# A change to a kernel

A Trainium2 kernel in raw Bass. Each change is traced through the code before it is run; then its result is given, and at the end why.

## The inputs

From the reference program:

~~~python
D_MODEL = 1024
BATCH = 1
SEQ = 256
DEPTH = 4
DEC_BATCH = 8
DEC_SEQ = 8
PAST_LEN = 2048
PAGE_SIZE = 128
N_MIXERS = 4
EPS = 1e-6
CHUNK = 128
D_A = D_MODEL
A_GROUPS = 8
A_GDIM = D_A // A_GROUPS
POOL_WINDOWS = (2, 4, 8, 16)
POOL_GROUPS = len(POOL_WINDOWS)
POOL_GDIM = D_MODEL // POOL_GROUPS
POOL_BUF = max(POOL_WINDOWS) - 1
D_C = D_MODEL
CONV_WIDTH = 31
CONV_BUF = CONV_WIDTH - 1
GDN_HEADS = 8
GDN_DK = 128
GDN_DV = 128
GDN_CONV = 4
GDN_BUF = GDN_CONV - 1
GDN_QKV = GDN_HEADS * (2 * GDN_DK + GDN_DV)
GDN_CHUNK = 64
D_FF = 2816
FFN_CONV = 3
FFN_BUF = FFN_CONV - 1
N_A = (DEPTH + 3) // 4
N_B = (DEPTH + 2) // 4
N_C = (DEPTH + 1) // 4
N_D = DEPTH // 4
kernel_name = 'hybrid_chunkmlp_pool_conformer_gdn_step'
F32 = jnp.float32
~~~

The reference program's inputs, by name, type and shape:

~~~text
x_prompt: float32 [1, 256, 1024]
x_sample: float32 [8, 8, 1024]
state_pool: float32 [1, 8, 15, 1024]
state_conv: float32 [1, 8, 30, 1024]
state_gdn_conv: float32 [1, 8, 3, 3072]
state_gdn_S: float32 [1, 8, 8, 128, 128]
state_ffn_conv: float32 [4, 8, 2, 2816]
norm_mix_g: float32 [4, 1024]
norm_ffn_g: float32 [4, 1024]
norm_final_g: float32 [1024]
a_w_in: float32 [1, 1024, 2048]
a_b_in: float32 [1, 2048]
a_ln_g: float32 [1, 1024]
a_ln_b: float32 [1, 1024]
a_w_s: float32 [1, 8, 128, 128]
a_b_s: float32 [1, 8, 128]
a_w_out: float32 [1, 1024, 1024]
b_w_grp: float32 [1, 4, 256, 256]
b_scale: float32 [1, 1024]
c_w_pw1: float32 [1, 1024, 2048]
c_b_pw1: float32 [1, 2048]
c_w_dw: float32 [1, 31, 1024]
c_b_dw: float32 [1, 1024]
c_ln_g: float32 [1, 1024]
c_ln_b: float32 [1, 1024]
c_w_pw2: float32 [1, 1024, 1024]
c_b_pw2: float32 [1, 1024]
d_w_qkv: float32 [1, 1024, 3072]
d_w_conv: float32 [1, 4, 3072]
d_w_ab: float32 [1, 1024, 16]
d_dt_bias: float32 [1, 8]
d_a_log: float32 [1, 8]
d_w_g: float32 [1, 1024, 1024]
d_o_norm_g: float32 [1, 128]
d_w_out: float32 [1, 1024, 1024]
f_w_up: float32 [4, 1024, 5632]
f_w_dw: float32 [4, 3, 2816]
f_b_dw: float32 [4, 2816]
f_w_down: float32 [4, 2816, 1024]
~~~

## The kernel

This version passes the check below. Parts that the changes do not touch are left out, as marked.

~~~python
from contextlib import ExitStack
import concourse.bass as bass
from concourse import mybir
F32 = mybir.dt.float32
F32R = mybir.dt.float32r
ACT = mybir.ActivationFunctionType
ALU = mybir.AluOpType
P = 128
D = 1024
KT = D // P
SEQ, NB, DEC = 256, 8, 8
NT = SEQ + NB * DEC
DEPTH = 4
DFF = 2816
FT = DFF // P
PARTS = ((0, 6), (6, 11), (11, 17), (17, 22))
EPS = 1e-6
SLOTS = 4
# ... lines 19 to 22 left out
DVETAPS = tuple(CONVW - p - a for p, a in zip(PETAPS, ACTTAPS))
POOLW = (2, 4, 8, 16)
XPARTS = ((0, 2), (2, 5), (5, 8))
CHUNK = 64
CHUNKS = SEQ // CHUNK
# ... lines 28 to 33 stand in the diff
def _columns():
    at, out = 0, {}
# ... lines 36 to 50 left out
START, _u = {}, 0
for _n, _l, _c, _w in PHASES:
    START[_n, _l] = _u
# ... lines 54 to 69 left out
class Steps:
    def __init__(self, eng, sem):
        self.eng, self.sem, self.n, self.off = eng, sem, 0, 0
    def mark(self, ins):
        ins.then_inc(self.sem, 1)
        self.n += 1
    def wait(self, but=0):
        self.eng.wait_ge(self.sem, self.off + (self.n - but))
    def enter(self, b, first, per):
        self.at, self.per = self.n, per
# ... lines 80 to 86 left out
def trunk_kernel(nc, t, out, layers=DEPTH):
    ctx = ExitStack()
    with ctx:
        def sb(name, shape, dt=F32):
            return ctx.enter_context(nc.sbuf_tensor(name, shape, dt))
        def sem(name):
            return ctx.enter_context(nc.semaphore(name))
        bank = [ctx.enter_context(nc.psum_tensor(f"bank{i}", [P, 512], F32)) for i in range(8)]
        acc = bank[:4]
        stat = bank[4]
        mixb = bank[5:8]
        raw = [sb(f"raw{i}", [P, UNIT]) for i in range(SLOTS)]
# ... lines 99 to 110 left out
        GT = nc.alloc_sbuf_tensor_at("GT", [P, KT * NT], F32, offset=nc.sbuf_base - 4 * FT * NT)
# ... lines 112 to 115 left out
        R = sb("R", [P, NT])
# ... lines 117 to 132 left out
        raw_full = [sem(f"raw_full{i}") for i in range(SLOTS)]
        hi_ready, lo_ready, unit_done = sem("hi_ready"), sem("lo_ready"), sem("unit_done")
        half_ready = sem("half_ready")
        evac = sem("psum_evacuated")
# ... lines 137 to 166 left out
        conv_taps, vf_ready, gated = sem("conv_taps"), sem("vf_ready"), sem("gated")
# ... lines 168 to 170 left out
        qk_ready, qk_hist, qk_tail = sem("qk_ready"), sem("qk_history"), sem("qk_tail")
        ab_v, ab_a, ab_t = sem("ab_vector"), sem("ab_scalar"), sem("ab_tensor")
# ... lines 173 to 181 left out
        sv_done, vs_ready, vs_turned, vns_ready = sem("sv_done"), sem("vs_ready"), sem("vs_turned"), sem("vns_ready")
        vx_ready, sdec_ready, sx_done, ss_ready = sem("vx_ready"), sem("sdec_ready"), sem("sx_done"), sem("ss_ready")
# ... lines 184 to 189 stand in the diff
        y_ready, y_stored, fout, stored = sem("y_ready"), sem("y_stored"), sem("fout"), sem("stored")
        def col(name, i=0):
            at = COL[name] + i if isinstance(i, int) else i + COL[name]
            return par[:, at:at + 1] if isinstance(at, int) else par[:, bass.ds(at, 1)]
        def tile_of(buf, m, width=NT):
            return buf[:, m * width:(m + 1) * width] if isinstance(m, int) else buf[:, bass.ds(m * width, width)]
        def prompt(ap):
            return ap[:, 0:SEQ]
# ... lines 198 to 213 left out
        at = 2 * KT * NT
# ... lines 215 to 223 left out
        at = KT * (2 * NB + 1) * 15
# ... lines 225 to 257 left out
        SS = two(NB * P)
# ... lines 259 to 273 left out
        dec, QT, eg = fsil, [a[:, 0:NT] for a in ftap], tmb
# ... lines 275 to 280 left out
        AB, XG, G1, RW, RN = kh[0], kh[1], LT[0], LT[1], TT[0]
        gT, KD = TT[1], kw[0]
# ... lines 283 to 286 left out
        scr_g = nc.dram_tensor("scr_g", [HEADS, 2, NT], F32).ap()
        scr_n = nc.dram_tensor("scr_n", [2 * HEADS, NT], F32).ap()
        GDN_STORED = 18 + 1 + 2 * HEADS
        ZEROS = 9 + len(zeroed) + len(VNs)
        BETA, GC, KDEC, EG = 0, 32, 64, 96
        C_BETA, C_GC, C_KDEC, C_EG, C_BEG = (HEADS * i for i in range(5))
        def tile3(ap):
            return ap.rearrange("p (n t) -> p n t", n=3)
        def bcast(ap, n, w):
# ... lines 296 to 302 stand in the diff
        NORMS = 2 * layers
# ... lines 304 to 306 left out
        def _(sp):
# ... lines 308 to 310 left out
            def load(name, l, b, k):
# ... lines 312 to 316 left out
                if name == "b_grp":
                    sp.dma_start(raw[k][:, 0:4 * P].rearrange("p (u n) -> p u n", u=2),
                                 arr[2 * k:2 * k + 2].rearrange("u p n -> p u n")).then_inc(raw_full[k], 16)
                    return
                if name == "f_down":
                    a, z = PARTS[k][0] * P, PARTS[k][1] * P
                    src = arr[b, :, a:z] if isinstance(b, int) else \
                        arr[bass.ds(b, 1), :, a:z].rearrange("a p n -> (a p) n")
                else:
                    z, a = arr.shape[-1], 0
                    src = arr[b * 4 + k, :, :] if isinstance(b, int) else \
                        arr[bass.ds(b * 4 + k, 1), :, :].rearrange("a p n -> (a p) n")
                sp.dma_start(raw[k][:, 0:z - a], src).then_inc(raw_full[k], 16)
            def load_vg(j):
# ... lines 331 to 337 stand in the diff
                    sp.wait_ge(lo_ready, START["d_vg", 3] + 10)
                    src = t["d_vg"][4 * b + 3, :, :]
                else:
                    sp.wait_ge(late_lo, b)
                    sp.wait_ge(par_in, 16)
                    src = t["d_vg"][bass.ds(b * 4 + 3, 1), :, :].rearrange("a p n -> (a p) n")
# ... lines 344 to 349 stand in the diff
                sp.dma_start(scr_n, RN[0:2 * HEADS, 0:NT]).then_inc(rows_stored, 16)
            def gdn_state_stores(b):
                for x in range(2):
# ... lines 353 to 355 left out
                    for name, buf in (("gdn_Sp", Sst[x]), ("gdn_Ss", SS[x])):
                        dst = out[name][h] if isinstance(h, int) else \
                            out[name][bass.ds(h, 1), :, :].rearrange("a p n -> (a p) n")
                        sp.dma_start(dst, buf).then_inc(stored, 16)
            def gdn_row_loads(b):
                for x in range(2):
                    h = b * 2 + x
                    if isinstance(b, int):
                        if x == 0:
                            sp.wait_ge(rows_stored, 48)
                            sp.wait_ge(lo_ready, START["d_vg", 3] + 12)
# ... lines 367 to 377 left out
                    sp.dma_start(raw[2 + x][:, 0:2 * NT], srcs[0].partition_broadcast(P)).then_inc(rows_in[x], 16)
                    sp.dma_start(gcb[x], srcs[1].partition_broadcast(P)).then_inc(rows_in[x], 16)
                    sp.dma_start(beb[x], srcs[2].partition_broadcast(P)).then_inc(rows_in[x], 16)
            def gdn_state_loads(b):
                for x in range(2):
# ... lines 383 to 389 left out
                    sp.dma_start(SS[x], src).then_inc(states_in[x], 16)
            for name, l, n, w in phases:
# ... lines 392 to 413 left out
                if name == "d_ab":
# ... lines 415 to 417 left out
                    sp.wait_ge(unit_done, START["d_ab", 3])
# ... lines 419 to 425 left out
                if name == "d_vg":
# ... lines 427 to 434 stand in the diff
                        load_gate(b)
# ... lines 436 to 439 left out
                if name == "d_out":
                    sp.wait_ge(late_lo, 4)
                    load(name, l, 0, 1)
                    sp.wait_ge(kq_ready, HEADS)
                    sp.wait_ge(eg_ready, HEADS)
                    sp.wait_ge(diff_ready, HEADS)
                    sp.wait_ge(diffi_ready, HEADS)
# ... lines 447 to 449 left out
                    sp.wait_ge(qk_tail, 24)
# ... lines 451 to 456 left out
                if name == "f_up" and l == 2:
# ... lines 458 to 461 left out
                    for m in range(KT):
                        z = tile_of(zpad, m, CW)
                        sp.dma_start(out["conv_p"][m], z[:, SEQ:SEQ + 30]).then_inc(stored, 16)
                        sp.dma_start(out["conv_s"][m], in_pad(z, 30, DEC, 30)).then_inc(stored, 16)
# ... lines 466 to 471 left out
                if name == "f_up":
                    if l == 0:
                        sp.wait_ge(unit_done, START["f_up", 0] + 1)
# ... lines 475 to 497 left out
        def _(pool):
# ... lines 499 to 506 left out
            def split_lo(u, k, w):
                pool.wait_ge(hi_ready, u + 1)
                if not isinstance(u, int) or u >= SLOTS:
                    pool.wait_ge(unit_done, u - (SLOTS - 1))
                half = w // P // 2 * P
                pool.tensor_tensor(wlo[k][:, 0:half], raw[k][:, 0:half], whi[k][:, 0:half].bitcast(F32),
                                   ALU.subtract).then_inc(half_ready, 1)
                pool.tensor_tensor(wlo[k][:, half:w], raw[k][:, half:w], whi[k][:, half:w].bitcast(F32),
                                   ALU.subtract).then_inc(lo_ready, 1)
# ... lines 516 to 551 left out
            def head_lo(h):
                for x in range(2):
                    pool.wait_ge(h_hi, h + (htile(3, False) + x + 1))
                    pool.tensor_tensor(tile_of(Hl, h + x), hbuf[x][:, :], tile_of(Hh, h + x).bitcast(F32),
                                       ALU.subtract).then_inc(h_ready, 1)
# ... lines 557 to 562 left out
            def gate_low(b):
                pool.wait_ge(late_hi, b + 1)
                pool.tensor_tensor(wlo[1][:, :], raw[1][:, :], whi[1][:, :].bitcast(F32), ALU.subtract).then_inc(late_lo, 1)
            def gdn_pair(b, last=False):
                for x in range(2):
# ... lines 568 to 570 left out
                    pool.tensor_tensor(WQ[x][:, 0:NT], qh[x][:, 0:NT], eg[x][:, :], ALU.mult).then_inc(qe_ready, 1)
                if isinstance(b, int) and b == 0:
                    pool.wait_ge(masks_ready, 2)
                for lev in range(5):
                    n = 3 if lev < 2 else 2
                    for x in range(2):
                        if lev == 0:
                            pool.wait_ge(l_ready, b * 2 + (x + 1))
                            pool.wait_ge(tt_ready, b * 2 + (x + 1))
                        pool.tensor_tensor(LV[x][lev].rearrange("p (n t) -> p n t", n=n),
# ... lines 581 to 588 stand in the diff
                        h = b * 2 + x
                        pool.wait_ge(nd_ready, h + 1)
                        pool.tensor_tensor(dec[x][:, 0:NT], mstrict[:, 0:NT], ndif[x], ALU.subtract).then_inc(diff_ready, 1)
                        pool.wait_ge(qt_ready, h + 1)
                        pool.tensor_tensor(deci[x], mincl[:, 0:NT], ndif[x], ALU.subtract).then_inc(diffi_ready, 1)
                    gate_low(b + 1)
                for x in range(2):
                    h = b * 2 + x
                    pool.wait_ge(sv_done, h + 1)
                    last = sampled(eg[x][:, SEQ:NT])[:, :, DEC - 1:DEC].to_broadcast([P, NB, P])
                    pool.tensor_tensor(sampled(SS[x]), sampled(SS[x]), last, ALU.mult).then_inc(sdec_ready, 1)
                for x in range(2):
                    h = b * 2 + x
                    pool.wait_ge(vns_ready, h + 1)
                    if isinstance(b, int) and h == 0:
                        pool.wait_ge(mseq_ready, 1)
                    pool.tensor_tensor(sampled(VX[x][:, 0:512], NB // 2), bcast(VNs[x], NB // 2, P),
                                       mseq[:, 0:NB // 2].rearrange("p (b t) -> p b t", t=1).to_broadcast([P, NB // 2, P]),
# ... lines 607 to 612 stand in the diff
                n, o = B[0:64, BANDN:BANDO], B[0:120, BANDO:BW]
                G.mark(pool.memset(B[:, 16:BW], 1.0 / w))
                G.mark(pool.tensor_copy(B[:, 0:16], par[:, COL["inv"] + 16 * g:COL["inv"] + 16 * g + 16]))
                G.wait()
                G.mark(pool.affine_select(out=x, in_=x, compare_op=ALU.is_ge, fill=0.0, base=0,
                                          pattern=[[1, P + 16]], channel_multiplier=-1))
                G.mark(pool.affine_select(out=y, in_=y, compare_op=ALU.is_ge, fill=0.0, base=0,
                                          pattern=[[1, P]], channel_multiplier=-1))
                n3, o3 = sampled(n), sampled(o)
# ... lines 622 to 625 left out
                G.wait()
# ... lines 627 to 632 left out
                pool.affine_select(out=o3, in_=o3, compare_op=ALU.is_ge, fill=0.0, base=14,
                                   pattern=[[15, NB], [0, DEC]], channel_multiplier=-1).then_inc(band_ready, 1)
                G.wait()
                G.mark(pool.affine_select(out=n3, in_=n3, compare_op=ALU.is_ge, fill=0.0, base=w - 1,
                                          pattern=[[-DEC, NB], [-1, DEC]], channel_multiplier=1))
                pool.tensor_tensor(x[:, 0:P], x[:, 0:P], ident[:, :], ALU.subtract).then_inc(band_ready, 1)
                pool.tensor_tensor(y, y, ident[:, :], ALU.subtract).then_inc(band_ready, 1)
                G.wait()
                pool.tensor_tensor(n, n, ident[0:64, 0:64], ALU.subtract).then_inc(band_ready, 1)
            def pool_copies(m):
                x, new = tile_of(Gf, m), pnew[:, m * 135:(m + 1) * 135]
                pool.wait_ge(g_hi, 2 * KT + m + 1)
                pool.tensor_copy(new[:, 0:15], x[:, SEQ - 15:SEQ]).then_inc(pool_copied, 1)
# ... lines 646 to 659 left out
            for name, l, n, w in phases:
                u0, first = START[name, l], 0
                if name == "a_in":
                    pool.wait_ge(half_ready, 2)
                    pool.wait_ge(lo_ready, 2)
                    for k in range(2, 8):
                        split_lo(k, k % 4, w)
                    first = 2
                    pool.wait_ge(mix_in, 48)
                    for ap, width in ((wsT, 128), (wbd, 64)):
                        v = ap.rearrange("p (g i) -> p g i", i=width)
                        pool.affine_select(out=v, in_=v, compare_op=ALU.is_ge, fill=0.0, base=0,
# ... lines 672 to 680 stand in the diff
                    pool.tensor_tensor(mseq[:, 0:NB // 2], mseq[:, 0:NB // 2], mseq[:, NB // 2:NB], ALU.add).then_inc(mseq_ready, 1)
                    scaled_keys(0)
                    gdn_pair(0)
                    with pool.Fori(1, 3) as b:
# ... lines 685 to 750 left out
        def _(pe):
# ... lines 752 to 942 left out
            if layers > 2:
                u0 = START["c_pw1", 2]
                def glu_units(m):
                    for v in range(2):
# ... lines 947 to 949 left out
                        else:
                            pe.wait_ge(evac, u - 1)
# ... lines 952 to 993 left out
                for m in range(3, KT):
                    pe.wait_ge(evac, u0 + m - 2)
                    unit(u0 + m, m % 4, Hh, Hl, acc[m % 4][:, 0:NT], range(KT))
                ffn(2)
            if layers > 3:
                u0 = START["d_ab", 3]
                pe.wait_ge(evac, u0 - 4)
# ... lines 1001 to 1015 left out
                for k in range(4):
                    pe.wait_ge(evac, u0 - 4 if k < 3 else u0)
# ... lines 1018 to 1025 left out
                for k in range(12):
# ... lines 1027 to 1029 left out
                    if k == 4:
                        pe.wait_ge(consts, ZEROS)
                        pe.wait_ge(ab_v, G_READY)
                        turn(mixb[2], G1).then_inc(ab_t, 1)
                    if k == 5:
                        pe.wait_ge(ab_a, GT_READY)
                        for c in range(3):
# ... lines 1037 to 1047 stand in the diff
                pe.wait_ge(ab_a, COLS_READY)
# ... lines 1049 to 1055 stand in the diff
                    def T(ap, c, w=P):
                        return ap[:, c * P:c * P + w]
                    def gate(a, z):
                        if a == 0:
                            pe.wait_ge(late_hi, b + 1)
                            pe.wait_ge(late_lo, b + 1)
                        for i in range(a, z):
                            kt, part = i // 3, i % 3
                            w = (whi[1], whi[1], wlo[1])[part][:, kt * P:(kt + 1) * P]
                            ins = nc.tensor.matmul(bank[5][:, 0:NT], w, tile_of((Gh, Gl, Gh)[part], kt),
                                                   start=i == 0, stop=i == 3 * KT - 1)
                        if z == 3 * KT:
                            ins.then_inc(late_done, 1)
# ... lines 1069 to 1086 left out
                    for x in range(2):
                        h = b * 2 + x
# ... lines 1089 to 1099 stand in the diff
                        if lev == 0:
                            pe.wait_ge(t_ready, b * 2 + (x + 1))
# ... lines 1102 to 1124 left out
                            ins = nc.tensor.matmul(T(bank[4 * x + 2], c), T(Bm[x], c), T(TT[x], c), start=True, stop=True)
                        ins.then_inc(tb_done, 1)
# ... lines 1127 to 1133 stand in the diff
                                keys_by_queries(1, bank[6])
                            if lev < 4:
                                change(lev, x)
# ... lines 1137 to 1143 stand in the diff
                        pe.wait_ge(qt_ready, b * 2 + (x + 1))
                        for c in T3:
# ... lines 1146 to 1216 left out
                u0, h0 = START["d_out", 3], htile(3, False)
# ... lines 1218 to 1222 left out
                for m in range(4, KT):
                    pe.wait_ge(evac, u0 + m - 2)
# ... lines 1225 to 1243 left out
        def _(act):
# ... lines 1245 to 1453 left out
            if layers > 2:
                u0 = START["c_pw1", 2]
                for m in range(KT):
# ... lines 1457 to 1469 left out
                    nc.scalar.activation(rep[:, 0:32, :], overlapped(z), ACT.Copy).then_inc(rep_ready, 1)
# ... lines 1471 to 1485 left out
                nc.scalar.activation(sd[:, :], acc[3][:, 0:NT], ACT.Sqrt, scale=1.0 / D, bias=eps[:, 0:1]).then_inc(ln_std, 1)
# ... lines 1487 to 1496 left out
            if layers > 3:
# ... lines 1498 to 1504 left out
                def qk_history(n, st, i):
                    nc.scalar.activation(in_pad(fpad[i], 3, 0, 3), sampled(tile_of(fst, st, 24)),
                                         ACT.Copy).then_inc(qk_hist, 1)
                def qk_body(b, first=False, last=False):
                    for k in range(4):
                        n, i = b * 4 + k, k % 2
                        st = b * 6 + (k // 2 * 3 + k % 2)
# ... lines 1512 to 1523 left out
                        nc.scalar.activation(sample(tile_of(qk, n)), rest, ACT.Silu).then_inc(qk_ready, 1)
                        new = tile_of(fnew, st, 27).rearrange("p (b t) -> p b t", b=NB + 1)
                        nc.scalar.activation(new, tails(fpad[i], 3), ACT.Copy).then_inc(qk_tail, 1)
# ... lines 1527 to 1536 left out
                qk_body(3, last=True)
                u0 = START["d_vg", 3]
                def gate_high(b):
                    act.wait_ge(late_in, b * 16 + 16)
                    if isinstance(b, int) and b == 0:
                        act.wait_ge(unit_done, START["d_vg", 3] + 10)
                    else:
                        act.wait_ge(late_done, b)
# ... lines 1545 to 1555 stand in the diff
                        square(15, 1)
                    act.wait_ge(conv_taps, n + 1)
                    separate(h)
                    at = padded_at(3)
                    rest = ftq[x][:, at:at + NB * 11].rearrange("p (b t) -> p b t", b=NB)[:, :, 0:DEC]
                    nc.scalar.activation(prompt(tile_of(VT, h)), ftq[x][:, 0:SEQ], ACT.Silu)
# ... lines 1562 to 1606 stand in the diff
                        dst = dec[k % 2][:, 0:NT] if k < 2 else deci[k % 2]
                        nc.scalar.activation(dst, dst, ACT.Exp).then_inc(decay_ready, 1)
                def growth(b):
                    for x in range(2):
                        act.wait_ge(rows_in[x], b * 48 + 48)
                        nc.scalar.activation(eg[x][:, :], gcb[x], ACT.Exp).then_inc(eg_ready, 1)
                def values(b):
                    for x in range(2):
                        separate(b)
# ... lines 1616 to 1621 stand in the diff
                nc.scalar.activation(mlev[5], mixb[0][:, 0:P], ACT.Copy).then_inc(masks_ready, 1)
                decays(0)
                def gdn_pair(b, last=False):
# ... lines 1625 to 1635 left out
                    for x in range(2):
                        act.wait_ge(t_turned, b * 2 + (x + 1))
                        nc.scalar.activation(Tm[x], bank[4 * x][:, 0:TW], ACT.Copy).then_inc(t_ready, 1)
                        if x == 0:
                            values_scaled(0)
                    for lev in range(5):
                        w = (3 if lev < 2 else 2) * P
                        for x in range(2):
                            act.wait_ge(lt_done, b * 10 + (2 * lev + x + 1))
                            nc.scalar.activation(Bm[x][:, 0:w], bank[4 * x][:, 0:w], ACT.Copy).then_inc(b_ready, 1)
# ... lines 1646 to 1651 left out
                    def gated_late():
                        act.wait_ge(late_evac, b + 1)
                        separate(b)
                        nc.scalar.activation(tile_of(GT, b * 2 + 1), tile_of(GT, b * 2 + 1), ACT.Silu).then_inc(gated, 1)
# ... lines 1656 to 1681 left out
                    if not last:
                        act.wait_ge(s_ready, b * 8 + 8)
                        act.wait_ge(sdec_ready, b * 2 + 2)
# ... lines 1685 to 1701 left out
        def _(dve):
            S = Steps(dve, dve_steps)
            vec = nc.vector
            def hidden_lo(t_, kt, i):
                dve.wait_ge(h_hi, t_ + 1)
                vec.tensor_tensor(tile_of(Hl, kt), hbuf[i][:, :], tile_of(Hh, kt).bitcast(F32),
                                  ALU.subtract).then_inc(h_ready, 1)
# ... lines 1709 to 1946 left out
            if layers > 2:
# ... lines 1948 to 1969 left out
                def taps(m, first, end):
                    last = DVETAPS[m] - 1
                    if first == 0:
                        dve.wait_ge(rep_ready, m + 1)
                    for k in range(first, end):
# ... lines 1975 to 1980 left out
                        else:
                            ins = vec.scalar_tensor_tensor(out=o if k < last else blocks(tile_of(Z3, m)), in0=src,
                                                           scalar=w, in1=o, op0=ALU.mult, op1=ALU.add)
                        S.mark(ins)
                    if first <= last < end:
                        z = tile_of(Z3, m)
                        S.wait()
                        S.mark(vec.tensor_tensor(z, z, taken[1 - last % 2][:, 0:NT], ALU.add))
                def combine(m):
                    dve.wait_ge(conv_done, m + 1)
                    S.wait()
                    z = tile_of(Z3, m)
                    ins = vec.tensor_tensor(z, z, mixb[m % 2][:, 0:NT], ALU.add)
                    if m == KT - 1:
                        S.mark(ins)
                        S.wait()
                        dve.wait_ge(prod_sums, 4 * m + 7)
                        ins = vec.tensor_tensor(z, z, product_slots(m)[1], ALU.add)
# ... lines 1999 to 2020 left out
                for m in range(KT):
                    if m >= 2:
                        dve.wait_ge(h_mid, h0 + m - 1)
                    vec.tensor_tensor(tmp[m % 2][:, :], tile_of(Z3, m), R[:, :], ALU.mult).then_inc(ca_done, 1)
# ... lines 2025 to 2030 left out
            if layers > 3:
# ... lines 2032 to 2040 left out
                dve.wait_ge(unit_done, START["d_ab", 3] + 4)
                vec.tensor_tensor(AB[:, 0:NT], acc[3][:, 0:NT], R[:, :], ALU.mult).then_inc(evac, 4)
                dve.wait_ge(evac, START["d_ab", 3] + 4)
                vec.tensor_scalar(XG[:, 0:NT], AB[:, 0:NT], col("d_dt"), None, ALU.add).then_inc(ab_v, 1)
                dve.wait_ge(ab_v, 1)
                vec.scalar_tensor_tensor(out=KD[:, 0:NT], in0=XG[:, 0:NT], scalar=-1.0, in1=XG[:, 0:NT],
                                         op0=ALU.mult, op1=ALU.max).then_inc(ab_v, 1)
                def qk_front(u, n, k, i, st):
                    at, w = padded_at(3), QW - 3
                    fp, ft = fpad[i], ftq[i][:, 0:w]
                    dve.wait_ge(unit_done, u + 1)
                    dve.wait_ge(qk_hist, n + 1)
                    S.mark(vec.tensor_tensor(fp[:, 3:at], prompt(acc[k]), prompt(R), ALU.mult))
                    vec.tensor_tensor(in_pad(fp, 3, 3, DEC), sample(acc[k]), sample(R), ALU.mult).then_inc(evac, 1)
                    dve.wait_ge(evac, u + 1)
                    S.wait()
                    S.mark(vec.tensor_scalar(ft, fp[:, 0:w], col("d_cw", st * 4), None, ALU.mult))
                    for c in range(1, 4):
                        S.wait()
                        ins = vec.scalar_tensor_tensor(out=ft, in0=fp[:, c:w + c], scalar=col("d_cw", st * 4 + c),
                                                       in1=ft, op0=ALU.mult, op1=ALU.add)
                        if c < 3:
                            S.mark(ins)
                    ins.then_inc(conv_taps, 1)
                def qk_body(b, halves=(0, 1, 2, 3)):
                    u0 = START["d_qk", 3]
                    for k in halves:
                        qk_front(b * 4 + (u0 + k), b * 4 + k, k, k % 2, b * 6 + (k // 2 * 3 + k % 2))
                qk_body(0)
                with dve.Fori(1, 4) as b:
# ... lines 2071 to 2117 stand in the diff
                def keys(b, x):
# ... lines 2119 to 2123 left out
                def differences(b, x, dst, mask):
# ... lines 2125 to 2127 left out
                    for c in range(3):
# ... lines 2129 to 2131 left out
                        ins = vec.scalar_tensor_tensor(out=dst[x][:, a:z], in0=gcb[x][:, a:z], scalar=sc, in1=mask[:, a:z],
# ... lines 2133 to 2136 left out
                def head_invert(h, x, i):
                    dve.wait_ge(osd_ready, h + (x + 1))
                    q = sq[x][:, NT // 4 * i:NT // 4 * (i + 1)]
                    S.mark(vec.reciprocal(q, q))
                def head_scale(h, x):
                    S.wait()
                    dve.wait_ge(og_ready, h + (x + 1))
                    vec.tensor_tensor(hbuf[x][:, :], hbuf[x][:, :], sq[x][:, 0:NT], ALU.mult).then_inc(h_mid, 1)
                S.wait()
# ... lines 2146 to 2151 stand in the diff
                def gdn_pair(b, last=False):
                    later = not (isinstance(b, int) and b == 0)
                    for x in range(2):
# ... lines 2155 to 2160 left out
                        S.wait()
                        vec.tensor_tensor(tile3(TT[x]), bcast(ident[:, :], 3, P), tile3(Bm[x]), ALU.subtract)\
                            .then_inc(tt_ready, 1)
                    for x in range(2):
                        h, (ba, bb, bc, bd) = b * 2 + x, bank[4 * x:4 * x + 4]
                        dve.wait_ge(kv_turned, h + 1)
                        for dst, src, name in ((kw[x], bc, C_BEG), (kdec[x], bc, C_KDEC)):
                            ins = vec.tensor_tensor(tile3(dst), tile3(src[:, 0:TW]), column(name, h).to_broadcast([P, 3, P]),
# ... lines 2169 to 2173 left out
                    for lev in range(5):
# ... lines 2175 to 2192 left out
                        if lev == 4:
                            dve.wait_ge(late_done, b + 1)
                            vec.tensor_tensor(tile_of(GT, b * 2 + 1), bank[5][:, 0:NT], R[:, :], ALU.mult).then_inc(late_evac, 1)
# ... lines 2196 to 2201 left out
                    for c in range(CHUNKS):
                        r = c % 2 * CHUNK
                        for x in range(2):
# ... lines 2205 to 2208 left out
                            vec.tensor_copy(VN[x][r:r + CHUNK, c * P:(c + 1) * P],
                                            bank[4 * x + 1][r:r + CHUNK, c * P:(c + 1) * P]).then_inc(vn_ready, 1)
# ... lines 2211 to 2239 left out
                    for x in range(2):
                        h = b * 2 + x
                        dve.wait_ge(sx_done, h + 1)
                        dve.wait_ge(sdec_ready, h + 1)
                        S.mark(vec.tensor_tensor(SS[x][:, 0:512], SS[x][:, 0:512], bank[4 * x][:, :], ALU.add))
                        vec.tensor_tensor(SS[x][:, 512:1024], SS[x][:, 512:1024], bank[4 * x + 1][:, :], ALU.add)\
                            .then_inc(ss_ready, 1)
                        dve.wait_ge(osq_ready, h + 1)
# ... lines 2248 to 2253 stand in the diff
                with dve.Fori(1, 3) as b:
# ... lines 2255 to 2267 left out
            vec.reciprocal(R[:, 0:3], sd[:, 0:3]).then_inc(end_inverse, 1)
# ... lines 2269 to 2343 left out
    lev = [((j // (2 * s) == q // (2 * s)) & (j % (2 * s) >= s) & (q % (2 * s) < s)) for s in (2, 4, 8, 16, 32)]
    lev = [(j // 2 == q // 2) & (j < q)] + lev
# ... lines 2346 to 2393 left out
~~~

## The check

Each version is built for the chip and then run in the instruction-level simulator with its race detector on. The run must end, and the outputs must be finite and agree with the reference within bounds. A version can fail by a data race, a semaphore race, a deadlock, NaN or inf, wrong values, a read of memory that it has not written, or a refusal by the build. The simulator fills memory that was never written with NaN and refuses most reads of bytes that still belong to an earlier tile. The race detector takes semaphore waits and drains, with what follows from them, as order. Queue order serves between TensorE's matmuls and transposes, except in the row-tile case below; on another engine it does not order a compute instruction's write after an earlier compute instruction's read, whatever the distance. It also counts as data races, when nothing orders them, two engines on one PSUM bank and 32-partition quadrant, reads included; two matmuls from different row tiles of one tiling mode into one bank and quadrant; and two Pool instructions in which different Q7 cores both read or both write the same 16 partitions, the cores being counted from each operand's start partition. A wait on an engine's compute instruction covers its earlier compute instructions. Most reads of SBUF or PSUM bytes last written under another tensor's name are refused, padding included.

## Change 1, to the kernel above

~~~diff
--- before.py
+++ after.py
@@ -28,6 +28,7 @@
 TW = 3 * P
 HEADS = 8
 UNIT = KT * P
+VG = ("v0", "g0", "v1", "v2", "g2", "v3", "v4", "v5", "v6", "v7", "g4", "g6")
 def padded(h):
     return h + SEQ + NB * (h + DEC)
 FW, PW, CW, QW = padded(2), padded(15), padded(30), padded(3)
@@ -184,6 +185,7 @@
         vn_ready, ws_done, su_done, s_ready = sem("vn_ready"), sem("ws_done"), sem("su_done"), sem("s_ready")
         o_done, osq_ready, osum_done, osd_ready = sem("o_done"), sem("osq_ready"), sem("osum_done"), sem("osd_ready")
         mseq_ready = sem("mseq_ready")
+        cum_ready, cum_done, gc_ready = sem("cum_ready"), sem("cum_done"), sem("gc_ready")
         late_in, late_hi, late_lo = sem("late_in"), sem("late_hi"), sem("late_lo")
         late_done, late_evac = sem("late_done"), sem("late_evac")
         end_std, end_inverse, end_spread = sem("end_std"), sem("end_inverse"), sem("end_spread")
@@ -296,7 +298,7 @@
             return ap.rearrange("p (n t) -> p n t", n=1).to_broadcast([P, n, w])
         def sampled(ap, n=NB):
             return ap.rearrange("p (b t) -> p b t", b=n)
-        G_READY, RW_READY, RN_READY, ROWS_READY = 3, 4, 5, 6
+        G_READY, RN_READY, ROWS_READY = 3, 4, 5
         LN_READY, GT_READY, BETA_READY, SQRT_READY, RW_READY_A, COLS_READY = 3, 4, 5, 7, 9, 10
         PAIR_STEPS = 14
         block = ctx.enter_context(nc.Block())
@@ -331,7 +333,9 @@
                 u, k = START["d_vg", 3] + j, j % 4
                 sp.wait_ge(half_ready, u - (SLOTS - 1))
                 sp.wait_ge(lo_ready, u - (SLOTS - 1))
-                sp.dma_start(raw[k][:, 0:UNIT], t["d_vg"][j // 3 * 4 + j % 3, :, :]).then_inc(raw_full[k], 16)
+                h = int(VG[j][1])
+                at = h // 2 * 4 + h % 2 * 2 + (VG[j][0] == "g")
+                sp.dma_start(raw[k][:, 0:UNIT], t["d_vg"][at, :, :]).then_inc(raw_full[k], 16)
             def load_gate(b):
                 if isinstance(b, int):
                     sp.wait_ge(half_ready, START["d_vg", 3] + 10)
@@ -344,6 +348,7 @@
                 sp.dma_start(raw[1][:, 0:UNIT], src).then_inc(late_in, 16)
             def gdn_stores():
                 sp.wait_ge(ab_v, ROWS_READY)
+                sp.wait_ge(gc_ready, 1)
                 sp.wait_ge(ab_a, BETA_READY)
                 sp.dma_start(scr_g[:, 0, :], RW[GC:GC + HEADS, 0:NT]).then_inc(rows_stored, 16)
                 sp.dma_start(scr_g[:, 1, :], RW[BETA:BETA + HEADS, 0:NT]).then_inc(rows_stored, 16)
@@ -427,8 +432,8 @@
                     for j in range(n):
                         load_vg(j)
                     load("d_out", l, 0, 0)
+                    gdn_stores()
                     load_gate(0)
-                    gdn_stores()
                     gdn_row_loads(0)
                     gdn_state_loads(0)
                     with sp.Fori(1, 4) as b:
@@ -581,8 +586,7 @@
                                            LT[x][:, 0:n * P].rearrange("p (n t) -> p n t", n=n),
                                            bcast(mlev[lev + 1], n, P), ALU.mult).then_inc(lv_ready, 1)
                 if last:
-                    for k in range(1, 4):
-                        split_lo(START["d_out", 3] + k, k, UNIT)
+                    split_lo(START["d_out", 3] + 1, 1, UNIT)
                 else:
                     scaled_keys(b + 1)
                     for x in range(2):
@@ -607,6 +611,9 @@
                                        ALU.mult).then_inc(vx_ready, 1)
                 if not (isinstance(b, int) and b == 0):
                     head_lo(b * 2 - 2)
+                if last:
+                    for k in range(2, 4):
+                        split_lo(START["d_out", 3] + k, k, UNIT)
             def pooling_bands(g):
                 w, B = POOLW[g], band[g]
                 x, y = B[:, BAND0:BAND1], B[:, BAND1:BANDN]
@@ -672,9 +679,15 @@
                                            pattern=[[0, KT], [1, width]], channel_multiplier=-1)\
                             .then_inc(consts, 1)
                 if name == "d_vg":
-                    with pool.Fori(0, 3) as b:
-                        for k in range(4):
-                            split_lo(b * 4 + (u0 + k), k, UNIT)
+                    for k in range(10):
+                        split_lo(u0 + k, k % 4, UNIT)
+                    pool.wait_ge(cum_ready, 1)
+                    for a, n_, w_ in ((0, CHUNKS, CHUNK), (SEQ, NB, DEC)):
+                        g = G1[:, a:a + n_ * w_].rearrange("p (n t) -> p n t", n=n_)
+                        pool.tensor_tensor(KD[:, a:a + n_ * w_].rearrange("p (n t) -> p n t", n=n_),
+                                           g[:, :, w_ - 1:w_].to_broadcast([P, n_, w_]), g, ALU.subtract).then_inc(cum_done, 1)
+                    for k in range(10, 12):
+                        split_lo(u0 + k, k % 4, UNIT)
                     split_lo(START["d_out", 3], 0, UNIT)
                     gate_low(0)
                     pool.wait_ge(gdn_in, 32)
@@ -1037,11 +1050,11 @@
                             ins = nc.tensor.matmul(mixb[2][:, c * P:(c + 1) * P], gT[:, c * P:(c + 1) * P],
                                                    mincl[:, c * P:(c + 1) * P], start=True, stop=True)
                         ins.then_inc(ab_t, 1)
-                    if k == 9:
+                    if k == 6:
                         pe.wait_ge(ab_v, RN_READY)
                         turn(mixb[0], rnc, w=16).then_inc(ab_t, 1)
-                    if k == 10:
-                        pe.wait_ge(ab_v, RW_READY)
+                    if k == 9:
+                        pe.wait_ge(cum_done, 2)
                         pe.wait_ge(ab_a, RW_READY_A)
                         turn(mixb[2], RW).then_inc(ab_t, 1)
                 pe.wait_ge(ab_v, ROWS_READY)
@@ -1049,7 +1062,7 @@
                 for i in range(1, 6):
                     dst = mixb[2][:, (i - 1) * P:i * P] if i < 5 else mixb[0][:, 0:P]
                     nc.tensor.transpose(dst, mlev[i], ident[:, :]).then_inc(masks_turned, 1)
-                pe.wait_ge(evac, u0 + 12)
+                pe.wait_ge(evac, u0 + 10)
                 pe.wait_ge(qk_ready, 24)
                 def gdn_pair(b):
                     T3 = range(3)
@@ -1089,11 +1102,12 @@
                         if not isinstance(b, int):
                             pe.wait_ge(osd_ready, b * 2 + (x - 1))
                             pe.wait_ge(og_ready, b * 2 + (x - 1))
+                        if isinstance(b, int) and x == 0:
+                            pe.wait_ge(evac, START["d_vg", 3] + 12)
                         turn(bank[4 * x + 2], kh[x])
                         pe.wait_ge(vf_ready, h + 1)
                         turn(bank[4 * x + 3], vf[x]).then_inc(kv_turned, 1)
-                        if x == 1:
-                            gate(0, 3)
+                        gate(*((0, 3), (3, 8))[x])
                         pe.wait_ge(tt_ready, h + 1)
                         turn(bank[4 * x], TT[x]).then_inc(t_turned, 1)
                     def below(lev, x):
@@ -1127,7 +1141,7 @@
                     for lev in range(5):
                         for x in range(2):
                             below(lev, x)
-                        gate(*((3, 5), (7, 9), (12, 14), (17, 19), (22, 24))[lev])
+                        gate(*((8, 9), (11, 12), (14, 15), (17, 18), (20, 24))[lev])
                         for x in range(2):
                             if lev == 0 and x == 1:
                                 pe.wait_ge(kv_scaled, b * 2 + 2)
@@ -1137,7 +1151,7 @@
                             else:
                                 last_change_turned(x)
                         if lev < 4:
-                            gate(*((5, 7), (9, 12), (14, 17), (19, 22))[lev])
+                            gate(*((9, 11), (12, 14), (15, 17), (18, 20))[lev])
                     for x in range(2):
                         ba, bb, bc, bd = bank[4 * x:4 * x + 4]
                         pe.wait_ge(inv_ready, b * 10 + (9 + x))
@@ -1545,11 +1559,10 @@
                     nc.scalar.activation(whi[1][:, :], raw[1][:, :], ACT.Copy).then_inc(late_hi, 1)
                 def ring_hi(u):
                     split_hi(u, 16 * (u // 4 + 1), u % 4, UNIT)
-                def vg_half(b, x):
-                    h, uv = b * 2 + x, u0 + 3 * b + 2 * x
-                    n, st = b * 2 + (16 + x), b * 6 + (3 * x + 2)
-                    if h < HEADS - 1:
-                        ring_hi(uv + 3)
+                def value(h):
+                    j, x = VG.index(f"v{h}"), h % 2
+                    n, st = 16 + h, h // 2 * 6 + 3 * x + 2
+                    ring_hi(u0 + j + 3)
                     if h == 0:
                         act.wait_ge(qk_ready, 16)
                         act.wait_ge(l2sums, 14)
@@ -1562,45 +1575,50 @@
                     nc.scalar.activation(sample(tile_of(VT, h)), rest, ACT.Silu).then_inc(qk_ready, 1)
                     new = tile_of(fnew, st, 27).rearrange("p (b t) -> p b t", b=NB + 1)
                     nc.scalar.activation(new, tails(fpad[x], 3), ACT.Copy).then_inc(qk_tail, 1)
-                    if b < 3:
+                    if h < HEADS - 2:
                         qk_history(n + 2, st + 6, x)
-                    if x == 0:
-                        if b < 3:
-                            ring_hi(uv + 4)
-                        else:
-                            gate_high(0)
-                        act.wait_ge(evac, uv + 2)
-                        nc.scalar.activation(tile_of(GT, h), tile_of(GT, h), ACT.Silu).then_inc(gated, 1)
-                vg_half(0, 0)
+                def gate(h):
+                    j = VG.index(f"g{h}")
+                    if j < 10:
+                        ring_hi(u0 + j + 3)
+                    act.wait_ge(evac, u0 + j + 1)
+                    nc.scalar.activation(tile_of(GT, h), tile_of(GT, h), ACT.Silu).then_inc(gated, 1)
+                value(0)
+                gate(0)
                 act.wait_ge(ab_v, 2)
                 nc.scalar.activation(KD[:, 0:NT], KD[:, 0:NT], ACT.Exp, scale=-1.0).then_inc(ab_a, 1)
                 nc.scalar.activation(dc[:, 0:1], col("d_al"), ACT.Exp).then_inc(ab_a, 1)
                 act.wait_ge(ab_a, 1)
                 nc.scalar.activation(KD[:, 0:NT], KD[:, 0:NT], ACT.Ln, bias=ones[:, 0:1]).then_inc(ab_a, 1)
-                vg_half(0, 1)
-                vg_half(1, 0)
+                value(1)
+                value(2)
+                gate(2)
                 act.wait_ge(ab_t, 1)
                 nc.scalar.activation(gT, mixb[2][:, 0:TW], ACT.Copy).then_inc(ab_a, 1)
                 act.wait_ge(consts, ZEROS)
                 act.wait_ge(ab_v, 1)
                 nc.scalar.activation(RW[0:32, 0:NT], AB[0:32, 0:NT], ACT.Sigmoid).then_inc(ab_a, 1)
-                vg_half(1, 1)
                 act.wait_ge(l2sums, 16)
                 ns = mixb[0][:, 0:48].rearrange("p (c two) -> p c two", two=2)
                 rs = rnc.rearrange("p (c two) -> p c two", two=2)
                 nc.scalar.activation(rs[:, :, 0], ns[:, :, 0], ACT.Sqrt, scale=float(P), bias=dc[:, 1:2]).then_inc(ab_a, 1)
                 nc.scalar.activation(rs[:, :, 1], ns[:, :, 1], ACT.Sqrt, bias=eps[:, 0:1]).then_inc(ab_a, 1)
-                vg_half(2, 0)
-                act.wait_ge(ab_v, RW_READY)
+                value(3)
+                act.wait_ge(cum_ready, 1)
+                nc.scalar.activation(RW[GC:GC + 32, 0:NT], G1[GC:GC + 32, 0:NT], ACT.Copy).then_inc(gc_ready, 1)
+                value(4)
+                act.wait_ge(cum_done, 2)
                 nc.scalar.activation(RW[EG:EG + 32, 0:NT], G1[EG:EG + 32, 0:NT], ACT.Exp).then_inc(ab_a, 1)
                 nc.scalar.activation(RW[KDEC:KDEC + 32, 0:NT], KD[KDEC:KDEC + 32, 0:NT], ACT.Exp).then_inc(ab_a, 1)
-                vg_half(2, 1)
+                value(5)
+                value(6)
                 act.wait_ge(ab_t, 4)
                 nc.scalar.activation(cols.rearrange("p (n f h) -> p n f h", n=3, f=5)[:, :, 0:4, :],
                                      mixb[2][:, 0:TW].rearrange("p (n f h) -> p n f h", n=3, f=4)[:, :, :, 0:HEADS],
                                      ACT.Copy).then_inc(ab_a, 1)
-                vg_half(3, 0)
-                vg_half(3, 1)
+                value(7)
+                gate_high(0)
+                gate(4)
                 def decays(b):
                     for k in range(4):
                         act.wait_ge((diff_ready, diffi_ready)[k // 2], b * 2 + (k % 2 + 1))
@@ -1616,6 +1634,7 @@
                         nc.scalar.activation(vf[x][:, 0:NT], tile_of(VT, b * 2 + x), ACT.Copy).then_inc(vf_ready, 1)
                 act.wait_ge(qk_ready, 24)
                 values(0)
+                gate(6)
                 growth(0)
                 act.wait_ge(masks_turned, 5)
                 nc.scalar.activation(dmask[:, P:5 * P], mixb[2][:, :], ACT.Copy).then_inc(masks_ready, 1)
@@ -2071,47 +2090,43 @@
                     S.enter(b, 1, 4 * 4)
                     qk_body(b)
                 S.leave(1, 3)
-                def vg_half(b, x):
-                    uv, h = START["d_vg", 3] + 3 * b + 2 * x, b * 2 + x
-                    qk_front(uv, b * 2 + (16 + x), uv % 4, x, b * 6 + (3 * x + 2))
-                    if x == 0:
-                        dve.wait_ge(unit_done, uv + 2)
-                        vec.tensor_tensor(tile_of(GT, h), acc[(uv + 1) % 4][:, 0:NT], R[:, :], ALU.mult).then_inc(evac, 1)
-                vg_half(0, 0)
-                vg_half(0, 1)
+                def value(h):
+                    u, x = START["d_vg", 3] + VG.index(f"v{h}"), h % 2
+                    qk_front(u, 16 + h, u % 4, x, h // 2 * 6 + 3 * x + 2)
+                def gate(h):
+                    u = START["d_vg", 3] + VG.index(f"g{h}")
+                    dve.wait_ge(unit_done, u + 1)
+                    vec.tensor_tensor(tile_of(GT, h), acc[u % 4][:, 0:NT], R[:, :], ALU.mult).then_inc(evac, 1)
+                value(0)
+                gate(0)
+                value(1)
                 dve.wait_ge(ab_a, LN_READY)
                 S.mark(vec.scalar_tensor_tensor(out=KD[:, 0:NT], in0=XG[:, 0:NT], scalar=0.0, in1=KD[:, 0:NT],
                                                 op0=ALU.max, op1=ALU.add))
                 S.wait()
                 vec.tensor_scalar(G1[:, 0:NT], KD[:, 0:NT], dc[:, 0:1], -1.0, ALU.mult, ALU.mult).then_inc(ab_v, 1)
-                vg_half(1, 0)
-                vg_half(1, 1)
+                value(2)
+                gate(2)
+                value(3)
                 dve.wait_ge(ab_t, 2)
-                S.mark(vec.tensor_copy(G1[:, 0:NT], mixb[2][:, 0:NT]))
-                S.wait()
-                for a, n, w in ((0, CHUNKS, CHUNK), (SEQ, NB, DEC)):
-                    g = G1[:, a:a + n * w].rearrange("p (n t) -> p n t", n=n)
-                    S.mark(vec.tensor_tensor(KD[:, a:a + n * w].rearrange("p (n t) -> p n t", n=n),
-                                             g[:, :, w - 1:w].to_broadcast([P, n, w]), g, ALU.subtract))
-                vec.tensor_copy(RW[GC:GC + 32, 0:NT], G1[GC:GC + 32, 0:NT]).then_inc(ab_v, 1)
-                vg_half(2, 0)
+                vec.tensor_copy(G1[:, 0:NT], mixb[2][:, 0:NT]).then_inc(cum_ready, 1)
                 dve.wait_ge(ab_a, SQRT_READY)
                 vec.reciprocal(rnc, rnc).then_inc(ab_v, 1)
-                vg_half(2, 1)
+                value(4)
+                dve.wait_ge(ab_t, 3)
+                vec.tensor_copy(RN[0:16, 0:NT], mixb[0][0:16, 0:NT]).then_inc(ab_v, 1)
+                value(5)
                 mneg = dmask[:, 6 * P:6 * P + 2 * TW]
                 S.mark(vec.tensor_scalar(mneg, mneg, 1e30, 1e30, ALU.mult, ALU.subtract))
-                dve.wait_ge(ab_t, 3)
-                vec.tensor_copy(RN[0:16, 0:NT], mixb[0][0:16, 0:NT]).then_inc(ab_v, 1)
-                vg_half(3, 0)
+                value(6)
+                value(7)
                 dve.wait_ge(ab_a, COLS_READY)
                 S.wait()
                 c3 = tile3(cols)
                 S.mark(vec.tensor_tensor(c3[:, :, C_BEG:C_BEG + HEADS], c3[:, :, C_BETA:C_BETA + HEADS],
                                          c3[:, :, C_EG:C_EG + HEADS], ALU.mult))
-                vg_half(3, 1)
+                gate(4)
                 dve.wait_ge(rows_stored, 48)
-                dve.wait_ge(qk_tail, 24)
-                dve.wait_ge(gated, 4)
                 def column(name, h):
                     a = tile3(cols)
                     return a[:, :, name + h:name + h + 1] if isinstance(h, int) else a[:, :, bass.ds(h + name, 1)]
@@ -2146,6 +2161,8 @@
                 keys(0, 0)
                 keys(0, 1)
                 queries(0)
+                gate(6)
+                dve.wait_ge(qk_tail, 24)
                 for dst, mask in ((dec, mstrict), (deci, mincl)):
                     for x in range(2):
                         differences(0, x, dst, mask)
@@ -2248,6 +2265,8 @@
                         dve.wait_ge(h_ready, h + (htile(3, False) - 1))
                         if x == 1:
                             dve.wait_ge(gated, b + 5)
+                        elif isinstance(b, int) and b == 0:
+                            dve.wait_ge(gated, 4)
                         vec.scalar_tensor_tensor(out=hbuf[x][:, :], in0=bank[4 * x + 3][:, 0:NT], scalar=col("d_on"),
                                                  in1=tile_of(GT, h), op0=ALU.mult, op1=ALU.mult).then_inc(og_ready, 1)
                 gdn_pair(0)
~~~

### Trace

1. The hunks, in order.
- The table `VG` sets a new order for the twelve `d_vg` units.
- New semaphores are `cum_ready`, `cum_done` and `gc_ready`. `RW_READY` goes, `RN_READY` is 4 and `ROWS_READY` is 5.
- SP: `load_vg` indexes through `VG`, `gdn_stores` also waits `gc_ready`, and it now precedes `load_gate(0)`.
- Pool: `d_out` splits 2 and 3 move later. `d_vg` is unrolled, and the KD subtraction moves here.
- PE: the rnc turn is at k=6 and the RW turn at k=9. The pair is entered at evac +10, with a +12 wait before `bank[2]`. The `gate` chunks are redistributed, and the first now runs at x=0.
- ACT: `value`/`gate` replace `vg_half`, the GC copy moves here, and `gate(6)` follows `values(0)`.
- DVE: the same split. `gate(6)` follows `queries(0)`, the `qk_tail` wait follows it, and the `gated` wait moves into the pair.

2. Is the right weight loaded? v0 gives 0, g0 gives 1, v1 gives 2, v2 gives 4, g4 gives 9, g6 gives 13 and v7 gives 14. The old formula used offsets 0, 1 and 2 within each four for v-even, g-even and v-odd. The three loads agree with it, and offset 3 remains the late gate.

3. ACT split order. `ring_hi(u0+j+3)` runs for j=0 (unit 3), j=1 (4), j=2 (5), j=3 (6), j=4 (7), j=5 (8), j=6 (9), j=7 (10), j=8 (11) and j=9 (12). The last is the first `d_out` unit. For g4, j is 10 and no split is made. Each unit occurs once, in order. `gate_high(0)` needs `unit_done` +10, which is v7 in slot 1, the last user of `whi[1]`.

4. DVE evacuation order is v0 g0 v1 v2 g2 v3 v4 v5 v6 v7 g4 g6, exactly indices 0 to 11. `evac` u+1 therefore names the right unit. History runs for h=0 to 5 and produces n=18 to 23, so every fpad reuse keeps its wait.

5. `ab_v` values: XG 1, KD max 2, G1 3, rnc 4, RN 5. These match G_READY=3, RN_READY=4 and ROWS_READY=5. `ab_a` runs 1, 2, 3 (Ln), 4 (gT), 5 (beta), 6 and 7 (roots), 8 and 9 (EG, KDEC), 10 (cols). These also match.

6. Does the cumulative chain hang? DVE copies G1 after v3 and `ab_t` 2. PE gives 2 at k=5 after `ab_a` 4, which ACT issues after g2 (index 4). DVE then needs `ab_a` 7, which ACT issues before value(3). PE k=6 takes `ab_v` 4. Pool reaches the subtraction after low split 9, whose high split starts ACT `value(4)`, and ACT waits `cum_done` only after value(4). PE k=9 waits for that and for `ab_a` 9. Units 10 and 11 follow on Pool and ACT. No cycle appears.

7. Data of that chain. KD's earlier reader is the G1 scaling, `ab_v` 3, which precedes PE's turn and thus `cum_ready`. Pool touches SBUF only, in full 128-partition operands. RW's GC copy precedes `ab_a` 8 and 9 on ACT, so PE's wait for 9 covers it. SP has `gc_ready`. The `mixb[2]` read by the DVE copy ends before `cum_done`, and so before the RW turn. It closes.

8. SP blocking in `gdn_stores` before `load_gate(0)`: the stores need `ab_v` 5, `gc_ready` and `ab_a` 5, none of which depends on the late gate. All unit loads were issued earlier. `rows_stored` still reaches 48. It closes.

9. Pair entry at evac +10. Units 8 and 9 are in banks 0 and 1; units 10 and 11 are in banks 2 and 3. The new +12 wait sits before `turn(bank[4 * x + 2], kh[x])` at x=0, so `bank[2]` and `bank[3]` are guarded. DVE reaches `gate(6)` after keys and queries, and unit 11 was issued on PE before the pair. The setup lines of the pair are left out.

10. Gate chunks: (0,3), (3,8), (8,9), (9,11), (11,12), (12,14), (14,15), (15,17), (17,18), (18,20), (20,24). They are contiguous and end at 24, with one start and one stop.

11. What does the earlier first chunk touch? It writes `bank[5]`, which is `mixb[0]`. In pair 0 the last content there is the fifth mask transpose, `mixb[0][:, 0:P]`, read by ACT in `nc.scalar.activation(mlev[5], mixb[0][:, 0:P], ACT.Copy)`, which gives `masks_ready` 2. What orders that read before the matmul?
- Waits printed ahead of it at x=0 are evac +12, `vf_ready` 1, `late_hi` 1 and `late_lo` 1.
- ACT's order is `gate_high(0)`, `gate(4)`, `values(0)`, `gate(6)`, `growth(0)`, the two mask copies, `decays(0)`. So `late_hi` and `vf_ready` come before the mask copy.
- `late_lo` is Pool's `gate_low(0)`, which depends on `late_hi`. The evac +12 increment is DVE's `gate(6)`, before `differences`. None covers the copy.

12. How was it covered before? The old `gate(0, 3)` stood under `if x == 1`, after x=0's `pe.wait_ge(tt_ready, h + 1)`. TT comes from the decayed L matrix, which needs `decays(0)`, and that follows the mask copies on ACT. The same wait covered `bank[7]` for x=1. In the new order `gate(0, 3)` comes before the x=0 `tt_ready` wait, so that cover is gone for `bank[5]`. A `masks_ready` wait in the unprinted PE setup could supply it. Pool has one in print; PE has none in print.

13. Later pairs: `bank[5]` was last read by DVE's SS addition for x=1. The x=0 wait `og_ready` b*2-1 covers only the earlier head. A `ss_ready` wait before the bank[4] products may cover it, but those lines are left out. This is a second, weaker exposure of the same move.

14. `gated`: x=0 of pair 0 waits 4, and x=1 waits b+5, so g0, g2, g4 and g6 are all done. Whether `keys` or `queries` write bytes read by the ACT tail copies before `qk_tail` 24 rests on unprinted aliases. `kh` was already live as AB and XG, so it is apart. `differences` still follows the wait.

15. Pool's `d_out` splits 2 and 3 now come after `head_lo`. Their users come after the pairs, and no printed wait needs them sooner.

16. Weighing. Order tables, counts and the cumulative chain hold. The exposed place is PE's write to `bank[5]` in pair 0 beside ACT's read of `mixb[0]`, the same bank and quadrants. The Trainium skill's PSUM page says a TensorE write and a ScalarE read on one bank and quadrant must be kept apart by a semaphore. No printed wait does so after the move. The forecast is a data race on that bank, tempered by the unprinted PE setup.

Verdict before the run: it fails with a data race (chance of passing: 44 in 100).

### Result

The version deadlocked.

~~~text
DeadlockException: Deadlock detected!
simulate(): machine quiescent with 18 timeline(s) still parked — deadlock:
  Core 0: PL waits for ACT, ACT waits for PL.
  The program has branches, so an instruction said to be still to come may never run.
  Core 0: PL is stuck at I-2382 (EventSemaphore, just before kernel.py:517): hi_ready (Sem104) is 313 and must be >= 315. ACT I-11512 (Activation, kernel.py:1263) would add 1, but comes 115 instructions after I-11225, where ACT is stuck; 42 more instructions would add to it.
  Core 0: ACT is stuck at I-11225 (EventSemaphore, just before kernel.py:1652): qe_ready (Sem200) is 2 and must be >= 3. PL I-2400 (TensorTensor, kernel.py:576) would add 1, but comes 10 instructions after I-2382, where PL is stuck; 3 more instructions would add to it.
  Core 0: DVE is stuck at I-14256 (TensorTensor, kernel.py:2196): bt_done (Sem215) is 8 and must be >= 9. PE I-7946 (Matmult, kernel.py:1129) would add 1, but comes 11 instructions after I-7931, where PE is stuck; 7 more instructions would add to it.
  Core 0: SP is stuck at I-944 (EventSemaphore, just before kernel.py:364): ss_ready (Sem231) is 2 and must be >= 3
~~~

## Trying a fix

No step of the trace found this. Pool waits for `hi_ready` 315, the wait of `split_lo` for unit 314. The count 313 ends with unit 312, which is `START["d_out", 3]`, so Pool is at `d_out` unit 2. `qe_ready` is 2, so only pair 0 has run. In Pool's `gdn_pair` the parameter `last` is rebound to a broadcast access pattern, `last = sampled(eg[x][:, SEQ:NT])...`. The change put a second `if last:` below it, after `head_lo`. The pattern counts as true, so pair 0 and the looped pair also issue splits 2 and 3. ACT is already in pair 1 and waits for `qe_ready` 3, while its missing high splits come 115 instructions later. DVE and SP are parked in pair 1 as well. The repair must keep the flag intact, so the pattern gets a name of its own. No other printed `gdn_pair` rebinds it.

~~~diff
--- before.py
+++ after.py
@@ -600,6 +600,6 @@
                     h = b * 2 + x
                     pool.wait_ge(sv_done, h + 1)
-                    last = sampled(eg[x][:, SEQ:NT])[:, :, DEC - 1:DEC].to_broadcast([P, NB, P])
-                    pool.tensor_tensor(sampled(SS[x]), sampled(SS[x]), last, ALU.mult).then_inc(sdec_ready, 1)
+                    grown = sampled(eg[x][:, SEQ:NT])[:, :, DEC - 1:DEC].to_broadcast([P, NB, P])
+                    pool.tensor_tensor(sampled(SS[x]), sampled(SS[x]), grown, ALU.mult).then_inc(sdec_ready, 1)
                 for x in range(2):
                     h = b * 2 + x
~~~

With `last` intact, only the final pair issues splits 2 and 3, in unit order after split 1, so Pool gets from pair 0 to the looped pair's `qe_ready` increments. The rename adds no wait, count or space. The risk is a fault that the deadlock hid: the earlier `gate(0, 3)` writes `bank[5]` without a printed wait on the mask copy or on the previous pair's state addition. Left-out waits likely cover both, which keeps a pass somewhat more likely than not. Chance of passing: 66 in 100.

The patched version passed the check.

The pass confirms the rebound flag as the fault, and the rename cures it. It adds no wait and gives up nothing of the change: splits 2 and 3 stay after `head_lo` in the last pair. The forecast guessed at left-out waits for `bank[5]`. The detector reported no race there, but which lines give that order stays unseen. The patched version was not run on a chip.

## Why change 1 failed

The deciding rule is Python name binding, seen in the code: an assignment to a parameter's name holds for the rest of that call unless it is assigned again, and each `if` acts on the value bound when the build reaches it. Before the change the only `if last:` stood above the assignment, so the overwrite did no harm. A chip would hang too: the Trainium skill's page on debugging hangs lists unsatisfiable semaphore waits as a cause.

The trace in hindsight. Step 15 failed. It said that splits 2 and 3 "now come after `head_lo`" and that their users come after the pairs. It took the moved test to mean the same as the first and asked only who needs the splits, never who supplies their `hi_ready`. The assignment stands in print between the two tests. SP's `sp.wait_ge(late_lo, 4)` before `load(name, l, 0, 1)`, and the row loads into `raw[2 + x]` during the pairs, suggest that these `d_out` units are not meant to be ready in pair 0.

Steps 11 to 13 and 16 put a race on `bank[5]`. The patched version keeps the same early `gate(0, 3)`, and the detector reported nothing there, so the order likely stands in lines not printed. Step 16 turned the lack of a printed wait into the leading fault. Step 6 cleared only the cumulative chain of a cycle, and no step ran Pool from pair 0 into pair 1.

To carry over. When a conditional block moves within a kernel-building function, check that no line between the old and new places rebinds the tested name, then run the block's semaphore waits for the first trip as well as the last.
